# A change to a kernel

A Trainium2 kernel in raw Bass. Each change is traced through the code before it is run; then its result is given, and at the end why.

## The inputs

From the reference program:

~~~python
D_MODEL = 1024
BATCH = 1
SEQ = 256
DEPTH = 2
GRID_W = 64
CTX_LEN = 256
N_MIXERS = 3
N_MOD = 9
D_FF = 2816
MACARON_W = 0.5
NORM_EPS = 1e-6
NEG_INF = -1e9
DA_HEADS = 8
DA_HEAD_DIM = 64
DA_Q_BLOCK = 128
ROPE_BASE = 10000.0
ROPE_PAIRS = DA_HEAD_DIM // 4
NA_HEADS = 16
NA_HEAD_DIM = D_MODEL // NA_HEADS
NA_ROWS = 8
NA_COLS = 16
RW_HEAD = 64
RW_HEADS = D_MODEL // RW_HEAD
RW_DECAY_LORA = 64
RW_AAA_LORA = 64
RW_GATE_LORA = 160
RW_LN_EPS = 64e-5
RMS_EPS = 1e-6
Q_BLOCK = 128
MLA_HEADS = 4
MLA_NOPE = 64
MLA_ROPE = 32
MLA_V = 64
MLA_Q_LORA = 256
MLA_KV_LORA = 128
MLA_WIDTH = MLA_HEADS * MLA_V
ROPE_THETA = 10000.0
GDN_HEADS = 4
GDN_DK = 128
GDN_DV = 128
GDN_CONV = 4
GDN_CHUNK = 64
GDN_WIDTH = GDN_HEADS * GDN_DV
MOBA_HEADS = 4
MOBA_DH = 64
MOBA_BLOCK = 256
MOBA_TOPK = 3
MOBA_WIDTH = MOBA_HEADS * MOBA_DH
T5_BUCKETS = 32
T5_MAX_DIST = 2048
MIX_WIDTH = MLA_WIDTH + GDN_WIDTH + MOBA_WIDTH
IN_COLS = sum(IN_SIZES)
_drawn_inputs = setup_inputs
def setup_inputs(seed=0):
    out = dict(first_inputs(seed))
    for name, value in second_inputs(seed + 1).items():
        if name != "x":
            out[name + "_2"] = value
    return out
def setup_inputs(seed=0):
    import zlib
    import numpy as np
    out = dict(_drawn_inputs(seed))
    spreads = {}
    factors = {'da_subln_g': 3.15,
     'na_rpb': 5.884,
     'norm_w_2': 6.126,
     'mla_q_norm_2': 8.0,
     'mla_kv_norm_2': 8.0,
     'gdn_norm_w_2': 8.0,
     't5_table_2': 3.663,
     'final_norm_w_2': 2.808}
    for name, (base, spread) in spreads.items():
        noise = np.random.default_rng([zlib.crc32(name.encode()), seed]).standard_normal(out[name].shape)
        drawn = base * np.exp(spread * noise) if base else spread * noise
        out[name] = __import__('jax').numpy.asarray(drawn.astype(out[name].dtype))
    for name, factor in factors.items():
        out[name] = (out[name] * factor).astype(out[name].dtype)
    return out
~~~

## The kernel

This version passes the check below. Parts that the changes do not touch are left out, as marked.

~~~python
from contextlib import ExitStack, contextmanager
import numpy as np
import concourse.bass as bass
from concourse import mybir
F32 = mybir.dt.float32
F32R = mybir.dt.float32r
ALU = mybir.AluOpType
ACT = mybir.ActivationFunctionType
AX = mybir.AxisListType
P = 128
D = 1024
DC = D // P
CTX, SEQ = 256, 256
T = CTX + SEQ
# ... lines 15 to 20 left out
SLOT = DC * 256
# ... lines 22 to 24 left out
GRID_W = 64
# ... lines 26 to 28 left out
RPB_R, RPB_C = 2 * NA_ROWS - 1, 2 * NA_COLS - 1
SPAN = (ROWS - 1) * RPB_C + GRID_W
# ... lines 31 to 38 left out
TAB = 384
# ... lines 40 to 105 left out
STAT_W = 112
FIRST_TABLES = CONST_COLS["ones"][1]
class Tally:
    def __init__(self):
        self.n, self.term = 0, None
    def up(self, k=1):
        self.n += k
        return self.now()
    def now(self):
        return self.n if self.term is None else self.term + self.n
# ... lines 116 to 118 left out
        self.first, self.count, self.turn = first, count, None
    def take(self):
        bank = self.first + self.n % self.count
# ... lines 122 to 128 left out
        before = [t.n for t, _ in tallies]
# ... lines 130 to 141 left out
def build(nc, A, out, const, tab_dram, rows_dram):
    with ExitStack() as ctx:
        def sb(name, shape):
            return ctx.enter_context(nc.sbuf_tensor(name, shape, F32))
        def sem(name):
            return ctx.enter_context(nc.semaphore(name))
        banks = ctx.enter_context(nc.psum_tensor("banks", [P, 8, 512], F32))
        psum = [banks[:, b, :] for b in range(8)]
        hT = sb("hT", [P, DC, T])
        with nc.sbuf_tensor("scratch", [P, 2 * DC * T], F32) as scratch:
            pass
        uR = ctx.enter_context(nc.sbuf_tensor("uR", [P, 2, DC, T], F32R))
        with nc.sbuf_tensor("gR", [P, 2, F0, T], F32R) as gR:
            pass
        big = sb("big", [P, 24 * T])
        yT = sb("yT", [P, DC, T])
        wraw = sb("wraw", [P, 2, SLOT])
        wh = ctx.enter_context(nc.sbuf_tensor("wh", [P, 2, SLOT], F32R))
        wl = ctx.enter_context(nc.sbuf_tensor("wl", [P, 2, SLOT], F32R))
        cst = sb("cst", [P, CONSTS.shape[1]])
        vec = sb("vec", [P, 4, P])
# ... lines 163 to 168 stand in the diff
        half = sb("half", [P, 2, T])
        rootR = ctx.enter_context(nc.sbuf_tensor("rootR", [P, 2, 2 * TT], F32R))
        identR = ctx.enter_context(nc.sbuf_tensor("identR", [P, P], F32R))
        with nc.sbuf_tensor("ada_buf", [P, 768 + DC * ADA_N], F32) as ada_buf:
            pass
        brev = sb("brev", [P, 5, SEQ])
        prob = sb("prob", [P, 2, 2, T])
        probT = sb("probT", [P, 2, TT, P])
        maskb = sb("maskb", [P, 2, SEQ])
        probn = sb("probn", [P, 2, T])
        negm = sb("negm", [P, 2, 2, 2])
        rsum = sb("rsum", [P, 2, 2, 2])
        t5w = sb("t5w", [33, 5])
        galog = sb("galog", [P, LAYERS, 2, GH])
        gs = sb("gs", [P, 16, GN])
# ... lines 184 to 187 left out
        sc = sb("silu_c", [P, DC, 32])
# ... lines 189 to 196 left out
        HH = NA_H // 2
        yfree = yT[:, :, :].rearrange("p a b -> p (a b)")[:, 0:3 * HH * SPAN].rearrange("p (h n) -> p h n", h=3 * HH)
# ... lines 199 to 260 left out
        V_C, V_CC, V_NW = 96, 104, 112
# ... lines 262 to 271 left out
        w_lo = sem("w_lo")
        ada_full = sem("ada_full")
        fill_in = [sem(f"fill_in{j}") for j in range(2)]
        ada_rows = sem("ada_rows")
# ... lines 276 to 281 left out
        w_half = sem("w_half")
        n0_half = sem("n0_half")
        sums_full = sem("sums_full")
# ... lines 285 to 297 left out
        vec_step = sem("vec_step")
# ... lines 299 to 304 left out
        sq_ready = sem("sq_ready")
# ... lines 306 to 377 left out
        sq2_ready = sem("sq2_ready")
        p_ready = sem("p_ready")
# ... lines 380 to 412 left out
        HY = {0: (0, 256), 1: (256, 160), 2: (416, 256), **{3 + b: (672 + 256 * b, 256) for b in range(8)},
# ... lines 414 to 448 left out
        def last(l, order, *toks):
# ... lines 450 to 471 left out
                        take((l, *tok), "g", taken, len(taken))
            return plan, uses
        HP, HB_USES = hy_products()
        FIN_BANKS = ((0, 1), (7, 2))
        HY_DIAGS = [tok for tok in HY_DVE if tok[0] in ("Di", "Md", "Fd")]
        HY_STATS = [tok for tok in HY_DVE if tok[0] in ("St", "Ms", "Fs")]
# ... lines 478 to 484 stand in the diff
        FILLS = {"ffn00": 2, "da": 1, "ffn01": 2, "ffn10": 2, "na": 1}
        ADA_MID_FIRST, ADA_MID = 16, 4
        DA_PIECE, DA_TURNS, NA_TURN = 4, (4, 12), 4
        DA_STEPS = range(-8, 38)
        OUT_STEP = 30
        def da_unit(n):
            g, i = divmod(n + 8, 8)
            return (g, i) if g < 4 else (4, None)
        def da_rot(n):
            g, i = da_unit(n)
            first = 4 if g == 0 else 2
            return (0, 2, 1, 3)[i - first] if i is not None and first <= i < first + 4 else None
# ... lines 497 to 557 left out
        for st in run:
# ... lines 559 to 568 left out
        def _(sp):
# ... lines 570 to 577 left out
            def block_in(s, pairs):
                b = nblk.now()
                if not isinstance(b, int) or b >= 2:
                    sp.wait_ge(w_lo, b - 1)
                nblk.up()
                for dst, src in pairs:
                    sp.dma_start(dst, src).then_inc(w_in[s], 16)
            def stream(n, parts):
# ... lines 586 to 590 left out
                if nblk.n == 0:
# ... lines 592 to 596 left out
                    first = 1
                else:
                    first = 0
# ... lines 600 to 616 left out
            for st in run:
                if st.startswith("ffn"):
# ... lines 619 to 621 left out
                    for k0, kc in ((0, F0), (F0, FC - F0)):
                        def gates(s, b, k0=k0):
# ... lines 624 to 634 left out
                elif st == "na":
                    w = A["na_w_in"][0].rearrange("(k p) n -> p k n", p=P)
                    base = A["na_rpb"][0, 0, 0, 0:1]
                    def tables(hh):
                        for t in range(2):
                            for rr in range(2):
                                r = 2 * t + 1 - rr
                                at_ = base.offset + (hh * HH * RPB_R + NA_ROWS - 1 - r) * RPB_C + NA_COLS - GRID_W
                                src = bass.AP(tensor=base.tensor, offset=at_, ap=[[1, GRID_W], [RPB_R * RPB_C, HH], [1, SPAN]])
                                sp.dma_start(rawb[t][hh][64 * rr:64 * rr + 64], src).then_inc(rawb_in[hh], 16)
                    for b in range(12):
# ... lines 646 to 651 left out
                        elif b == 7:
                            sp.wait_ge(line_out, 16)
                            src = bass.AP(tensor=tab_dram.tensor, offset=tab_dram.offset, ap=[[1, P], [TAB, 5], [1, SEQ]])
                            sp.dma_start(brev[:, :, :], src).then_inc(brev_in, 16)
                    stream(4, columns(A[st + "_w_out"][0].rearrange("(k p) n -> p k n", p=P), DC, 256))
                elif st.startswith("hy"):
                    l = int(st[2])
                    w = A["w_in_2"][l].rearrange("(k p) n -> p k n", p=P)
                    for n, blk in enumerate(HY_BLOCKS):
                        c0, width = HY[blk]
# ... lines 662 to 682 left out
        def wide(ap, m):
            return bass.AP(tensor=ap.tensor, offset=ap.offset, ap=[ap.ap[0], ap.ap[1], [0, m]])
        def shape_of(st):
            return (CTX, [1]) if st in ("ffn11", "na") else (0, [0, 1])
        def triple(st, k):
            return ring3[:, 0 if k == 0 else 1 + k % 2] if st.startswith("ffn") else bigc[:, 3 * k:3 * k + 3, :]
        SUB = {"ffn00": (0, 0), "da": (0, 1), "ffn01": (0, 2), "ffn10": (1, 0), "na": (1, 1), "ffn11": (1, 2)}
        ident, flip, ones, upto = c("ident"), c("flip"), c("ones"), c("upto")
        STEPS = MLA_QK ** -0.5
        @block.tensor
        def _(pe):
# ... lines 694 to 696 left out
            mm = nc.tensor.matmul
# ... lines 698 to 724 left out
            def bank(pool, frees):
                b, full, free = pool.take()
                if not (isinstance(free, int) and free == 0):
                    pe.wait_ge(frees[b - pool.first], free)
# ... lines 729 to 733 left out
            def stats(groups, nt):
                o = sbank()
                for g, parts in enumerate(groups):
                    for t in range(nt):
                        for k, a in enumerate(parts):
                            ins = mm(o[:, g * nt + t:g * nt + t + STAT_W], a[:, t * P:t * P + P], ones[:, 0:STAT_W],
                                     start=(k == 0), stop=(k == len(parts) - 1))
                ins.then_inc(small_full, 1)
            def spread(n, o=None, full=small_full):
                pe.wait_ge(diag_ready, tl["diag"].up())
                o = sbank() if o is None else o
                for t in range(n // P):
                    for j in range(2):
                        ins = mm(o[:, t * P:t * P + P], column(j, t), identR[:, :], start=(j == 0), stop=(j == 1))
                ins.then_inc(full, 1)
            def own_stats(c0):
                pe.wait_ge(sum_ready, tl["sum"].up())
                pe.wait_ge(sq_ready, tl["sq"].up(DC))
                stats([[normsum[:, c0:T], yT[:, DC - 1, c0:T]]], (T - c0) // P)
# ... lines 753 to 755 left out
            def last_sums():
                pe.wait_ge(sq_ready, tl["sq"].up(DC))
                stats([[yT[:, DC - 2, CTX:T], yT[:, DC - 1, CTX:T]]], SEQ // P)
            def prenorm():
                first_sums()
                last_sums()
# ... lines 762 to 786 stand in the diff
                if n == 2:
                    fill_mul(st, 0, o)
                spread(T - c0)
                if n == 2:
                    ada_turn(turned)
                if n:
# ... lines 793 to 799 left out
            def product_step(o, a, b, first, last):
                mm(o, a[0], b[0], start=first, stop=False)
                mm(o, a[0], b[1], start=False, stop=False)
                return mm(o, a[1], b[0], start=False, stop=last)
            def pair(os, w, rhs, waits):
                for k in range(DC):
                    pe.wait_ge(u_ready, waits[k])
                    ins = [product_step(os[j], both(w, k, slice(j * P, j * P + P)), rhs(k), k == 0, k == DC - 1)
                           for j in range(2)]
                return ins
            def together(os, ws, rhs, waits, rhs2=None):
                for k in range(DC):
                    pe.wait_ge(u_ready, waits[k])
                    ins = [product_step(o, both(ws[j // 2], k, slice(j % 2 * P, j % 2 * P + P)), (rhs2 if j == 2 and rhs2 else rhs)(k),
                                        k == 0, k == DC - 1) for j, o in enumerate(os)]
                return ins
            def weights(s, kc, width):
                pe.wait_ge(w_lo, tl["w"].up())
                return [w[:, s, 0:kc * width].rearrange("p (k n) -> p k n", k=kc) for w in (wh, wl)]
            def first_weights():
                w = weights(0, DC, 256)
                pe.wait_ge(w_half, tl["half"].up())
# ... lines 822 to 841 left out
            def da_heads():
# ... lines 843 to 858 left out
                for n in DA_STEPS:
# ... lines 860 to 881 left out
                    if h is not None:
                        pe.wait_ge(sq_ready, tl["sq"].up())
# ... lines 884 to 1026 left out
            def hybrid(l):
# ... lines 1028 to 1041 left out
                def four(o, pairs):
                    for h in range(GH):
                        parts = pairs(h)
                        for k, (a, b) in enumerate(parts):
                            ins = mm(o[:, h * P:h * P + P], a, b, start=(k == 0), stop=(k == len(parts) - 1))
                    ins.then_inc(hg_full, 1)
                def turned(o, src):
                    for h in range(GH):
                        ins = nc.tensor.transpose(o[:, h * P:h * P + P], src(h), ident)
                    ins.then_inc(hg_full, 1)
                for tok in HY_PE:
                    kind, *at_ = tok
                    if kind == "W":
                        n, j = at_
                        b = HY_BLOCKS.index(n)
                        width = HY[n][1]
                        if b == 0:
                            w[n] = weights(0, DC, width)
                            take("W", n)
                            for ins in pair([psum[b][:, 0:SEQ] for b in range(2)], w[n], lambda k: both(u2, k, slice(CTX, T)), [u0 + k + 1 for k in range(DC)]):
                                pass
# ... lines 1063 to 1070 stand in the diff
                                           [(both(u2, k, slice(CTX + j * P, CTX + j * P + P)), both(w[n], k), None)
                                            for k in range(DC)])
                        else:
                            a, e = {1: [(0, P), (64, 160)]}.get(n, [(0, P), (P, 2 * P)])[j]
                            ins = product3(o[0:e - a, j * SEQ:j * SEQ + SEQ],
                                           [(both(w[n], k, slice(a, e)), both(u2, k, slice(CTX, T)), None) for k in range(DC)])
                        if j:
                            ins.then_inc(hw_full, 1)
                    elif kind == "St":
                        g = at_[0]
                        pe.wait_ge(silu_set, last(l, HY_ACT, ("S", 3 + 2 * g), ("S", 4 + 2 * g)))
                        o = take(*tok)
                        for c_ in range(4):
                            for t in range(2):
                                src = qsq[:, c_, t * P:t * P + P] if g == 0 else hsq[:, 4 + c_, t * P:t * P + P]
                                ins = mm(o[:, 2 * c_ + t:2 * c_ + t + 1], src, ones[:, 0:1], start=True, stop=True)
                        ins.then_inc(hg_full, 1)
                    elif kind in ("Di", "Fd"):
# ... lines 1089 to 1091 left out
                        mm(o, ones, d, start=True, stop=True).then_inc(hg_full, 1)
                    elif kind == "T":
                        src, t = at_
                        if src == 4:
                            pe.wait_ge(qk_ready, last(l, HY_DVE, ("Sc", 1, 0), ("Sc", 1, 1)))
                        else:
                            pe.wait_ge(silu_set, last(l, HY_ACT, ("S", 7), ("S", 8)))
                        turned(take(*tok), lambda h: cvo[:, src + h, t * P:t * P + P])
                    elif kind == "Cu":
                        pe.wait_ge(gate_set, l + 1)
                        o = take(*tok)
                        mm(o[:, 0:GN], upto, gs[:, 9, :], start=True, stop=True).then_inc(hg_full, 1)
# ... lines 1104 to 1107 left out
                    elif kind == "KK":
                        t = at_[0]
                        pe.wait_ge(qk_ready, last(l, HY_DVE, ("Sc", 1, 0), ("Sc", 1, 1)))
                        four(take(*tok), lambda h: [(cvo[:, 4 + h, t * P:t * P + P], cvo[:, 4 + h, t * P:t * P + P])])
                    elif kind == "QK":
                        t = at_[0]
                        pe.wait_ge(qk_ready, last(l, HY_DVE, ("Sc", 0, 0), ("Sc", 0, 1), ("Sc", 1, 0), ("Sc", 1, 1)))
# ... lines 1115 to 1176 left out
                    elif kind == "Ms":
                        pe.wait_ge(we_done, last(l, HY_ACT, ("We", 0), ("We", 1)))
# ... lines 1179 to 1186 left out
                    elif kind == "Md":
# ... lines 1188 to 1190 left out
                        mm(o[:, 0:SEQ], ones, d[:, 0:SEQ], start=True, stop=True).then_inc(hg_full, 1)
# ... lines 1192 to 1212 left out
                    elif kind == "Mv":
# ... lines 1214 to 1217 left out
                        mm(o, ckv[:, t * P:t * P + P], wukv[:, :], start=True, stop=True).then_inc(hg_full, 1)
# ... lines 1219 to 1230 left out
                    elif kind == "As":
# ... lines 1232 to 1237 left out
                        else:
                            pe.wait_ge(we_done, last(l, HY_ACT, ("We", 12), ("We", 13)))
# ... lines 1240 to 1250 left out
                    elif kind == "At":
                        i = at_[0]
                        nt = items[i]["tile"] + 1
# ... lines 1254 to 1259 left out
                    elif kind == "Av":
                        i = at_[0]
                        it, t = items[i], items[i]["tile"]
                        if i < 4:
                            pe.wait_ge(mv_ready, last(l, HY_ACT, *[("Mv", kt) for kt in range(t + 1)]))
# ... lines 1265 to 1318 left out
            for st in run:
                c0, streams = shape_of(st)
                if st.startswith("ffn"):
                    u0 = tl["u"].n
                    tl["u"].up(DC * len(streams))
                    def gates(first, carries):
# ... lines 1325 to 1340 left out
                    for part, kc in enumerate((F0, FC - F0)):
# ... lines 1342 to 1347 left out
                        if st == run[0] and part == 1:
# ... lines 1349 to 1352 left out
                            mm(o[0:5, 0:TAB], t5w[:, :], c("hot")[0:33, :], start=True, stop=True).then_inc(small_full, 1)
# ... lines 1354 to 1371 left out
            def final_turn(b):
                pe.wait_ge(fin_in, b + 1)
                for t in range(2):
                    bank_ = FIN_BANKS[b // 2][t]
                    if b % 2 == 0:
                        pe.wait_ge(hb_free[bank_], HB_USES[bank_])
# ... lines 1378 to 1389 left out
        def _(act):
# ... lines 1391 to 1394 left out
            def do(ins, *signals):
                ins.then_inc(act_step, 1)
                act.wait_ge(act_step, own.up())
                for s in signals:
                    act.sem_inc(s, 1)
# ... lines 1400 to 1423 left out
            def squares(c0):
                for k in range(DC):
                    act.wait_ge(h_ready, tl["h"].up())
                    A_(yT[:, k, c0:T], hT[:, k, c0:T], ACT.Square).then_inc(sq_ready, 1)
# ... lines 1428 to 1435 left out
            def last_scaled(l, sub, streams):
                act.wait_ge(p_ready, tl["p"].up())
# ... lines 1438 to 1447 left out
            def lead(s, n=SLOT):
                act.wait_ge(gemm_full, gemm.now())
# ... lines 1450 to 1456 left out
            def lead_halves():
                b = tl["split"].n
                tl["split"].up()
                act.wait_ge(gemm_full, gemm.now())
# ... lines 1461 to 1549 left out
            def hybrid(l):
                for k in range(DC):
                    act.wait_ge(n_ready, tl["n"].up())
                    A_(uR[:, 0, k, CTX:T], yT[:, k, CTX:T], ACT.Copy).then_inc(uh_ready, 1)
# ... lines 1554 to 1561 left out
                for tok in HY_ACT:
# ... lines 1563 to 1613 left out
                    elif kind == "T":
                        src, t = at_
                        if src == 4:
                            act.wait_ge(conv_done, last(l, HY_DVE, ("C", 3), ("C", 4)))
# ... lines 1618 to 1647 left out
                    elif kind == "Mq":
                        p = at_[0]
                        o, free = product(hg_full, *tok)
                        do(A_(mq[0:MLA_QK, 2 * p:2 * p + 2, :], o[0:MLA_QK, :].rearrange("p (a n) -> p a n", a=2), ACT.Copy,
                              scale=STEPS), free, mq_ready)
# ... lines 1653 to 1672 left out
                    elif kind == "At":
                        i = at_[0]
                        nt = items[i]["tile"] + 1
# ... lines 1676 to 1685 left out
                    elif kind == "U":
                        k = at_[0]
                        act.wait_ge(hw_full, HP[l, "W", HY_BLOCKS[-1]][2])
                        if k == 0:
                            act.wait_ge(y_taken, last(l, HY_DVE, *[("Y", i) for i in range(4)]))
                        elif k == 6:
                            act.wait_ge(y_taken, last(l, HY_DVE, *[("Y", i) for i in range(4, 8)]))
                        else:
                            act.wait_ge(y_scaled, count(l, HY_DVE, "Fc", k // 2 - 1))
                        A_(uR[:, 0, k:k + 2, CTX:T], yc[:, k:k + 2, :], ACT.Copy).then_inc(uh_ready, 1)
# ... lines 1696 to 1707 left out
            for tile, r, src in rows:
                act.dma_start(vraw[r:r + src.shape[0], tile, :], src).then_inc(vec_in, 16)
# ... lines 1710 to 1729 left out
            for st in run:
                c0, streams = shape_of(st)
                if st in SUB:
                    l, sub = SUB[st]
# ... lines 1734 to 1738 left out
                if st.startswith("ffn"):
                    w = T - c0
                    one = "p (a n) -> p a n"
                    for part, kc in enumerate((F0, FC - F0)):
                        carries = st in ADA_STAGES
                        ada, n0 = [(tl["ada"], 1)] if carries else [], tl["ada"].n
                        with repeat(act, kc // 2, (gemm, 4), (own, 6 + len(ada)), (tl["g"], 2), (tl["gm"], 2), (tl["w0"], 32),
                                    (tl["w1"], 32), (tl["split"], 2), *ada) as i:
                            ada_load(carries, n0, i)
                            for s in range(2):
                                o, _ = product()
                                act.wait_ge(g_ready, tl["g"].now())
# ... lines 1751 to 1802 left out
        def _(pool):
            var = Tally()
            def root(n, a=0):
# ... lines 1806 to 1809 left out
            for st in run:
                c0, streams = shape_of(st)
# ... lines 1812 to 1831 left out
        def _(dve):
# ... lines 1833 to 1836 left out
            def do(ins, *signals):
                ins.then_inc(vec_step, 1)
                dve.wait_ge(vec_step, own.up())
                for s in signals:
                    dve.sem_inc(s, 1)
# ... lines 1842 to 1864 left out
            def stt(out_, in0, scalar, in1, op0=ALU.mult, op1=ALU.mult):
                return V.scalar_tensor_tensor(out=out_, in0=in0, scalar=scalar, in1=in1, op0=op0, op1=op1)
            def squares_sum(c0):
                for k in range(DC - 1):
                    dve.wait_ge(sq_ready, tl["sq"].up())
# ... lines 1870 to 1875 left out
            def own_variance(c0):
                nt, a = (T - c0) // P, 4 + c0 // P
# ... lines 1878 to 1884 left out
            def own_parts(c0):
                dve.wait_ge(root_ready, tl["root"].up())
# ... lines 1887 to 1891 left out
            def norm(to, c0, streams, k, rs):
                if to in SUB:
                    V.tensor_tensor(yT[:, k, c0:T], hT[:, k, c0:T], rs[:, 0:T - c0], ALU.mult).then_inc(n_ready, 1)
                else:
                    scale = vec[:, 0, V_NW + int(to[2]) * DC + k:V_NW + int(to[2]) * DC + k + 1]
                    stt(yT[:, k, CTX:T], hT[:, k, CTX:T], scale, rs[:, CTX - c0:T - c0]).then_inc(n_ready, 1)
            def low(to, streams, k):
# ... lines 1899 to 1902 left out
                V.tensor_tensor(uR[:, 1, k, a], yT[:, k, a], uR[:, 0, k, a].bitcast(F32),
                                ALU.subtract).then_inc(u_ready, len(streams))
            def first_norm(to, c0, streams):
                rs, free = product(small)
                for k in range(DC + 1):
                    if k < DC:
                        norm(to, c0, streams, k, rs)
                    if k:
                        low(to, streams, k - 1)
                dve.sem_inc(free, 1)
            def rest(s, n=SLOT):
                dve.wait_ge(w_hi, tl["split"].up())
                do(V.tensor_tensor(wl[:, s, 0:n], wraw[:, s, 0:n], wh[:, s, 0:n].bitcast(F32), ALU.subtract), w_lo)
            def rest_next():
                b = tl["split"].n
                if b < len(SIZES):
                    rest(b % 2, SIZES[b])
            def rest_part(b, j, by_columns, *signals, ready=None):
                if b < len(SIZES):
                    if j == 0 and ready is not None:
                        dve.wait_ge(*ready)
                    elif j == 0 or ready is not None:
                        dve.wait_ge(w_hi, tl["split"].up())
                    n = SIZES[b] // 2
                    def half_of(x):
                        x = x[:, b % 2, 0:2 * n]
                        return x.rearrange("p (k n) -> p k n", k=DC)[:, :, j * P:j * P + P] if by_columns else x[:, j * n:j * n + n]
                    do(V.tensor_tensor(half_of(wl), half_of(wraw), half_of(wh).bitcast(F32), ALU.subtract), *signals)
            def residual(st, c0, streams, chunk, to):
# ... lines 1932 to 1937 stand in the diff
                        do(V.tensor_tensor(total[:, :, c0:T], total[:, :, c0:T], triple(st, k)[:, :, c0:T], ALU.add))
                for k in range(DC - 1):
                    chunk(k)
                    if k:
                        summed(k - 1)
                    if st.startswith("ffn") and k < DC - 2:
                        rest_next()
                    dve.wait_ge(gy_ready, tl["gy"].up())
                    do(V.tensor_tensor(triple(st, k)[:, 2, c0:T], yT[:, k, c0:T], hT[:, k, c0:T], ALU.mult))
# ... lines 1947 to 1949 left out
                    if not st.startswith("ffn") and k % 2 == 1:
                        if k < DC - 3:
                            rest_next()
                        else:
                            b = tl["split"].n
                            rest_part(b, 0, False)
                early_half = None
                if st.startswith("ffn"):
                    b = tl["split"].n
# ... lines 1959 to 2000 stand in the diff
                    if k == DC - 1:
                        dve.wait_ge(gy_ready, tl["gy"].up())
                    V.tensor_tensor(yT[:, k, c0:T], yT[:, k, c0:T], r[:, 0:T - c0], ALU.mult).then_inc(vec_step, 1)
                    scaled.append(own.up())
                def add(k):
# ... lines 2006 to 2016 stand in the diff
                    norm(to, c0, streams, k, rs)
                    if k:
                        low(to, streams, k - 1)
                    if k + 1 < DC:
                        add(k + 1)
                    if k + 2 < DC:
                        scale(k + 2)
                low(to, streams, DC - 1)
                dve.sem_inc(free, 1)
# ... lines 2026 to 2032 stand in the diff
                V.tensor_tensor(uR[:, 1, k, c0:T], bigc[:, k, c0:T], uR[:, 0, k, c0:T].bitcast(F32),
                                ALU.subtract).then_inc(on_ready, 1)
            obank = [0]
            def da_heads():
                items = list(da_items())
                exp0, pv0 = tl["exp"].n, tl["pv"].n
                for n in DA_STEPS:
# ... lines 2040 to 2045 left out
                    if 0 <= n < len(items):
# ... lines 2047 to 2049 left out
                        do(stt(lams[:, 5:6], rsum[:, b, 1, 1:2], lams[:, 4:5], sums1[:, n:n + 1]))
                        if n >= 2:
                            dve.wait_ge(tr_full, n - 1)
                        do(stt(probn[:, b, 0:nk], prob[:, b, 1, 0:nk], lams[:, 5:6], prob[:, b, 0, 0:nk], ALU.mult, ALU.add),
                           probn_ready)
                    h = da_head(n, 5)
                    if h is not None:
                        slot, _, full = GA["spread", h]
                        dve.wait_ge(ga_full, full)
                        do(stt(bigc[:, h, :], bigc[:, h, :], lams[:, 6:7], psum[slot]), ga_free[slot], head_ready)
# ... lines 2060 to 2064 left out
                    if h is not None:
                        dve.wait_ge(root_ready, tl["root"].up())
# ... lines 2067 to 2099 left out
            def na_heads():
# ... lines 2101 to 2117 left out
                for m in NA_STEPS:
# ... lines 2119 to 2132 left out
                    if r == 0 and 0 <= p < 8:
                        dve.wait_ge(pv_done, pv0 + 2 * p + 2)
                        do(V.tensor_copy(bigc[:, p, CTX:T], psum[7][:, 0:SEQ]), o_taken, head_ready)
# ... lines 2136 to 2140 left out
                    if i is not None:
# ... lines 2142 to 2145 left out
                        if i in (1, 3, 7):
                            rest_next()
                    for p in range(8):
                        if m == max(25 + p, 4 * p + 7):
                            split_heads(p, CTX)
                tl["exp"].up(NA_N)
                tl["pv"].up(NA_N)
                obank[0] += 8
            def hybrid(l):
# ... lines 2155 to 2162 stand in the diff
                root0 = tl["root"].n
                tl["root"].up(len(HY_STATS))
                def product(full_sem, *key):
                    taken, _, full = HP[(l, *key)]
                    dve.wait_ge(full_sem, full)
                    return psum[taken[0]], hb_free[taken[0]]
                def by_head(o):
# ... lines 2170 to 2177 left out
                def statistics(o, free, means):
                    for a, e, at_, inv, eps in means:
                        do(V.tensor_scalar(stat[:, 0, a:e], o[:, at_:at_ + e - a], inv, eps, ALU.mult, ALU.add))
                    dve.sem_inc(free, 1)
                    dve.sem_inc(var_ready, 1)
                for tok in HY_DVE:
                    kind, *at_ = tok
                    if kind == "Re":
                        rest_next()
                    elif kind == "C":
                        n = at_[0]
                        dve.wait_ge(we_done, count(l, HY_ACT, "We", n))
                        for k in range(2 * (n - 3), 2 * (n - 3) + 2):
                            for j in range(CONV - 1):
                                a = (l * CONV + j) * 12 + k
                                do(stt(cvo[:, k, :], convin[:, k, j:j + SEQ], vec[:, 3, a:a + 1], cvo[:, k, :], ALU.mult, ALU.add))
# ... lines 2194 to 2204 left out
                    elif kind in ("Di", "Fd", "Md"):
                        a, nt, d = hy_diag(tok)
# ... lines 2207 to 2346 left out
                    elif kind == "Y":
# ... lines 2348 to 2351 left out
                        gate = (mgate if k < 2 else cgate)[:, k % 2, t * P:t * P + P]
                        do(V.tensor_tensor(yc[:, (0, 1, 6, 7)[k], t * P:t * P + P], o[:, 0:P], gate, ALU.mult), free, y_taken)
                    elif kind == "V":
                        k = at_[0]
                        dve.wait_ge(uh_ready, tl["uh"].up())
                        V.tensor_tensor(uR[:, 1, k:k + 2, CTX:T], yc[:, k:k + 2, :],
                                        uR[:, 0, k:k + 2, CTX:T].bitcast(F32), ALU.subtract).then_inc(u_ready, 1)
                    elif kind == "Ss":
                        b = at_[0]
                        dve.wait_ge(sq_ready, tl["sq"].up(4 if b == 1 else 2))
                        do(V.tensor_tensor(two(normsum), two(normsum), yT[:, 2 * b:2 * b + 2, CTX:T], ALU.add))
                        if b == 2:
                            tl["sq"].up(2)
                            dve.sem_inc(sum_ready, 1)
                    elif kind == "Oe":
                        b = at_[0]
                        x = hT[:, 2 * b:2 * b + 2, CTX:T]
                        if b == 0:
                            dve.wait_ge(hw_full, HP[l, "O", 0, 1][2])
                            do(V.tensor_tensor(x, x, banks[:, 0:2, 0:SEQ], ALU.add), hb_free[0], hb_free[1], h_ready, h_ready)
                        else:
                            o, free = product(hw_full, "O", b)
                            do(V.tensor_tensor(x, x, two(o), ALU.add), free, h_ready, h_ready)
                        if l == LAYERS - 1:
                            for k in (2 * b, 2 * b + 1):
                                do(V.tensor_scalar(bigc[:, k, CTX:T], hT[:, k, CTX:T], vec[:, 1, V_FIN + k:V_FIN + k + 1], None,
                                                   ALU.mult))
                            dve.sem_inc(fin_in, 1)
# ... lines 2380 to 2385 stand in the diff
            do(V.tensor_copy(identR[:, :], ident))
            for j, r in enumerate((128, 89, 72, 96)):
                do(V.tensor_copy(vec[:, j, 0:r], o[:, j * P:j * P + r]))
            dve.sem_inc(free, 1)
            dve.sem_inc(vec_ready, 1)
            for l in range(LAYERS):
                do(V.tensor_copy(mod[:, l], wide(vec[:, 1 + l, 0:N_MOD * DC], 2)))
            for k in range(DC):
                o, free = product()
                do(V.tensor_copy(hT[:, k, :], o[:, :]), free, h_ready)
# ... lines 2396 to 2398 left out
            for j in range(2):
                do(V.tensor_tensor_reduce(half[:, 0, 0:64], lamv[:, 128 * j:128 * j + 64],
                                          lamv[:, 128 * j + 64:128 * j + 128], 1.0, 0.0, ALU.mult, ALU.add,
# ... lines 2402 to 2406 left out
            do(V.tensor_scalar(lams[:, 4:5], lams[:, 4:5], -LAM_INIT, None, ALU.add))
            do(V.tensor_scalar(lams[:, 6:7], vec[:, 1, V_SUB:V_SUB + 1], 1.0 - LAM_INIT, None, ALU.mult))
            for b in range(2):
                rest_next()
            dve.sem_inc(w_half, 1)
# ... lines 2412 to 2414 left out
            for st in run:
                c0, streams = shape_of(st)
                to = run[run.index(st) + 1] if st != run[-1] else None
                if st == run[0]:
                    first_norm(st, c0, streams)
                if st.startswith("ffn"):
# ... lines 2421 to 2458 left out
                    def add(k):
                        if k == DC - 2 and st in ADA_STAGES:
                            ada_add()
                        o, free = product()
                        do(V.tensor_tensor(yT[:, k, c0:T], yT[:, k, c0:T], o[:, 0:w], ALU.add), free, y_added)
# ... lines 2464 to 2506 left out
~~~

## The check

Each version is built for the chip and then run in the instruction-level simulator with its race detector on. The run must end, and the outputs must be finite and agree with the reference within bounds. A version can fail by a data race, a semaphore race, a deadlock, NaN or inf, wrong values, a read of memory that it has not written, or a refusal by the build. The simulator fills memory that was never written with NaN and refuses most reads of bytes that still belong to an earlier tile.

## Change 1, to the kernel above

~~~diff
--- before.py
+++ after.py
@@ -163,6 +163,7 @@
         mod = sb("mod", [P, LAYERS, N_MOD * DC, 2])
         coefA = sb("coefA", [P, 6, DC, 2])
         coefG = sb("coefG", [P, 6, DC, 2])
+        gate2 = sb("gate2", [P, 2, 2])
         lams = sb("lams", [P, 8])
         warm = sb("warm", [P, 1])
         stat = sb("stat", [P, 2, 32])
@@ -478,7 +479,8 @@
         def hy_diag(tok):
             a = {"Di": lambda g, p: (8 * g + 4 * p, 4), "Md": lambda p: (16 + 2 * p, 2), "Fd": lambda p: (24 + 4 * p, 4)}[tok[0]](*tok[1:])
             return (*a, diags[HY_DIAGS.index(tok) % 2])
-        SUM_BANKS = (0, 1, 2)
+        SUM_BANKS = (0, 1)
+        HALF_W = STAT_W // 2
         STAGES = ["ffn00", "da", "ffn01", "ffn10", "na", "ffn11", "hy0", "hy1"]
         run = STAGES
         ADA_STAGES = ("ffn00", "ffn01")
@@ -762,25 +764,32 @@
                 spread(SEQ)
             def postnorm(st, c0):
                 total, last8 = triple(st, 0), triple(st, DC - 1)
+                l, sub = SUB[st]
                 assert gemm.n % gemm.count == 0
-                def column_sums(a, src, first):
+                def column_sums(bank_, at_, n, src, by, first, last):
                     for t in range((T - c0) // P):
-                        ins = mm(psum[SUM_BANKS[a]][:, t * P:t * P + STAT_W], src[:, a, c0 + t * P:c0 + t * P + P],
-                                 ones[:, 0:STAT_W], start=first and t == 0,
-                                 stop=not first and t == (T - c0) // P - 1)
+                        a = c0 + t * P
+                        ins = mm(psum[bank_][:, t * P + at_:t * P + at_ + n], src[:, a:a + P], by(a // CTX),
+                                 start=first and t == 0, stop=last and t == (T - c0) // P - 1)
                     return ins
+                def half_ones(s):
+                    return ones[:, 0:HALF_W]
+                def all_ones(s):
+                    return ones[:, 0:STAT_W]
+                def one_and_gate2(s):
+                    return wide(gate2[:, s, :], HALF_W)
+                def gate(s):
+                    return wide(coefG[:, 3 * l + sub, DC - 1, s:s + 1], STAT_W)
                 for b in SUM_BANKS:
                     pe.wait_ge(gemm_free[b], gemm.n // gemm.count)
                 pe.wait_ge(sum_ready, tl["sum"].up())
-                column_sums(0, total, True)
-                column_sums(2, total, True)
+                column_sums(0, 0, HALF_W, total[:, 0], half_ones, True, False)
+                column_sums(0, HALF_W, HALF_W, total[:, 1], half_ones, False, False)
                 pe.wait_ge(sq_ready, tl["sq"].up(DC))
-                column_sums(0, last8, False).then_inc(sums_full, 1)
-                column_sums(1, total, True)
+                column_sums(0, 0, STAT_W, last8[:, 0], one_and_gate2, False, True).then_inc(sums_full, 1)
+                column_sums(1, 0, STAT_W, total[:, 2], all_ones, True, False)
                 pe.wait_ge(p_ready, tl["p"].up())
-                column_sums(2, last8, False)
-                pe.wait_ge(sq2_ready, tl["sq2"].up(DC))
-                column_sums(1, last8, False).then_inc(sums_full, 1)
+                column_sums(1, 0, STAT_W, last8[:, 2], gate, False, True).then_inc(sums_full, 1)
                 spread(T - c0)
                 to, n = run[run.index(st) + 1], FILLS.get(st, 0)
                 o, turned = (psum[0], psum[1]) if to in ("da", "na") else (psum[6], psum[7])
@@ -1063,8 +1072,14 @@
                             ins.then_inc(hw_full, 1)
                             continue
                         if j == 0:
-                            w[n] = weights(b % 2, DC, width)
+                            if b == 1:
+                                pe.wait_ge(w_half, tl["half"].up())
+                                w[n] = [x[:, 1, 0:DC * width].rearrange("p (k n) -> p k n", k=DC) for x in (wh, wl)]
+                            else:
+                                w[n] = weights(b % 2, DC, width)
                             w["o"] = take("W", n)
+                        elif b == 1:
+                            weights(1, DC, width)
                         o = w["o"]
                         if n in (11, 14):
                             ins = product3(o[:, j * width:j * width + width],
@@ -1932,6 +1947,8 @@
                 l, sub = SUB[st]
                 nt, old = (T - c0) // P, 4 + c0 // P
                 total = triple(st, 0)
+                gates = coefG[:, 3 * l + sub, DC - 1, :]
+                do(V.tensor_tensor(gate2[:, :, 1], gates, gates, ALU.mult))
                 def summed(k):
                     dve.wait_ge(sq2_ready, tl["sq2"].up())
                     if k:
@@ -1959,42 +1976,27 @@
                     early_half = (n0_half, tl["half"].up())
                     rest_part(b, 0, False, ready=early_half)
                 chunk(DC - 1)
-                mine = triple(st, DC - 1)
-                for s in streams:
-                    a = slice(s * CTX, s * CTX + SEQ)
-                    do(stt(mine[:, 2, a], yT[:, DC - 1, a], coefG[:, 3 * l + sub, DC - 1, s:s + 1], hT[:, DC - 1, a]),
-                       *([p_ready] if s == streams[-1] else []))
+                do(V.tensor_tensor(triple(st, DC - 1)[:, 2, c0:T], yT[:, DC - 1, c0:T], hT[:, DC - 1, c0:T], ALU.mult), p_ready)
                 tl["sq"].up(DC)
-                dve.wait_ge(sq_ready, tl["sq"].now())
-                def square(s):
-                    a = slice(s * CTX, s * CTX + SEQ)
-                    g = coefG[:, 3 * l + sub, DC - 1, s:s + 1]
-                    do(V.tensor_scalar(mine[:, 1, a], mine[:, 0, a], g, g, ALU.mult, ALU.mult),
-                       *([sq2_ready] if s == streams[-1] else []))
-                square(streams[0])
-                tl["sq2"].up()
+                rest_part(b, 1, False, w_lo, ready=early_half)
+                b += 1
                 x, root = stat[:, 0, 20:20 + nt], stat[:, 1, 0:nt]
-                own_sq, gated_sq, gated_h = [psum[n][:, 0:nt * P].rearrange("p (t n) -> p t n", n=P)[:, :, 0] for n in SUM_BANKS]
+                own_sq, gated_sq, gated_h = [psum[n][:, 0:nt * P].rearrange("p (t n) -> p t n", n=P)[:, :, a]
+                                             for n, a in ((0, 0), (0, HALF_W), (1, 0))]
                 dve.wait_ge(sums_full, tl["sums"].up())
                 do(V.tensor_scalar(stat[:, 0, 0:nt], own_sq, 1.0 / D, EPS, ALU.mult, ALU.add), var_ready)
-                for s in streams[1:]:
-                    square(s)
-                rest_part(b, 1, False, w_lo, ready=early_half)
-                b += 1
+                do(V.tensor_copy(x, gated_sq))
+                rest_part(b, 0, True, w_half)
                 dve.wait_ge(root_ready, tl["root"].up())
                 two_parts(0, nt)
                 dve.wait_ge(sums_full, tl["sums"].up())
-                do(V.tensor_tensor(x, gated_sq, root, ALU.mult))
+                do(V.tensor_tensor(x, x, root, ALU.mult))
                 do(stt(x, gated_h, 2.0, x, ALU.mult, ALU.add))
                 do(V.tensor_tensor(x, x, root, ALU.mult))
                 do(stt(x, x, 1.0 / D, stat[:, 0, old:old + nt], ALU.mult, ALU.add))
                 do(V.tensor_scalar(stat[:, 0, old:old + nt], x, EPS, None, ALU.max), var_ready)
-                if to in SUB:
-                    rest_part(b, 0, True, w_half)
-                else:
-                    rest_part(b, 0, False)
-                if to not in SUB or to == "na":
-                    rest_part(b, 1, to in SUB, w_lo)
+                if to == "na":
+                    rest_part(b, 1, True, w_lo)
                 r, free = product(small)
                 scaled, added = [], []
                 def scale(k):
@@ -2006,11 +2008,11 @@
                     dve.wait_ge(vec_step, scaled[k])
                     V.tensor_tensor(hT[:, k, c0:T], hT[:, k, c0:T], yT[:, k, c0:T], ALU.add).then_inc(vec_step, 1)
                     added.append(own.up())
+                scale(0)
                 dve.wait_ge(root_ready, tl["root"].up())
                 two_parts(old, nt)
-                scale(0)
+                add(0)
                 scale(1)
-                add(0)
                 rs, free2 = product(small)
                 for k in range(DC):
                     dve.wait_ge(vec_step, added[k])
@@ -2026,7 +2028,7 @@
                 dve.sem_inc(free2, 1)
                 if FILLS.get(st) == 2:
                     ada_add(psum[1] if to in ("da", "na") else psum[7])
-                if to in SUB and to != "na":
+                if to != "na":
                     rest_part(b, 1, True, w_lo)
             def split_heads(k, c0):
                 dve.wait_ge(uh_ready, tl["uh"].up())
@@ -2155,8 +2157,10 @@
                 if l:
                     pair_variance()
                     own_parts(CTX)
-                    rest_next()
+                    b = tl["split"].n
+                    rest_part(b, 0, True, w_half)
                     first_norm("hy1", CTX, [1])
+                    rest_part(b, 1, True, w_lo)
                 dve.sem_inc(v_hyb, 1)
                 do(V.memset(convin[:, :, 0:PAD], 0.0))
                 items = list(hy_items())
@@ -2380,6 +2384,7 @@
             dve.sem_inc(g_ready, 2)
             do(V.memset(sc[:, :, :], 0.0))
             do(V.memset(lams[:, 7:8], -0.5))
+            do(V.memset(gate2[:, :, 0], 1.0))
             do(V.memset(t5w[0:32, 4:5], 0.0))
             do(V.memset(t5w[32:33, :], 1.0), t5_set)
             o, free = product(small)
~~~

### Trace

1. Hunks in order.
   - A new SBUF tensor `gate2` [P,2,2] is added.
   - `SUM_BANKS` shrinks to (0, 1), and `HALF_W` = 56.
   - PE `postnorm` now sums into banks 0 and 1 with moving operands `ones`, `gate2` and `coefG`. It drops the `sq2_ready` wait.
   - PE `hybrid` gives block b == 1 a `w_half` wait at j = 0 and a `w_lo` wait at j = 1.
   - DVE `residual` writes `gate2` at its start, drops the gated square and the `sq2_ready` increment, takes `gated_sq` into `x` early, moves the weight splits and reorders `scale`/`add`.
   - DVE `hybrid` for l = 1 replaces `rest_next()` by two halves around `first_norm`.
   - A memset of `gate2[:, :, 0]` is added at startup.

2. Is the bank 0 accumulation sound? Take c0 = 0, so t = 0..3.
   - The first call starts at t = 0 with `start=True`. It covers columns 0..55, then 128..183, 256..311 and 384..439.
   - The Trainium skill's PSUM page says the first flag clears the bits of the whole 2 KiB bank over the written quadrants, and that clear bits mean overwrite. M is 128, so all quadrants are covered.
   - The second call, `column_sums(0, HALF_W, HALF_W, total[:, 1], half_ones, False, False)`, writes 56..111 of each group. Those bits are clear, so it overwrites.
   - The third call writes 0..111 of each group and adds everywhere.
   - The last column is 3*128 + 111 = 495, below 512. No second start falls in the bank. Bank 1 has one start and one closing call, so the flags hold.

3. Is the arithmetic the same?
   - `wide(gate2[:, s, :], HALF_W)` has dims [P],[1,2],[0,56]: 56 ones, then 56 copies of g². Columns 0..55 gain the sum of y², and columns 56..111 gain the sum of g²y².
   - The old code squared with `g, g, ALU.mult, ALU.mult`, which is the same quantity.
   - For the cross term, DVE now writes y*h, and `gate(s)` supplies g as the moving operand; before, `stt` multiplied by g.
   - The stream is `by(a // CTX)`: a = 0, 128, 256, 384 gives s = 0, 0, 1, 1. With c0 = 256, both t give 1.
   - DVE reads columns 0 and 56 of bank 0 and column 0 of bank 1, which match.

4. Are the operands legal? Output is [P,112], or [P,56] for the two `half_ones` calls. The moving operand from `gate2` or `coefG` is [P,2,56] or [P,1,112], fp32 and 112 elements, with a zero step in the last dim. Dim 0 remains the partition step. The Trainium skill forbids later dims that leave the row, and step 0 does not. Element counts agree; whether the builder compares ranks is not printed. This is a small residual risk of refusal.

5. Who writes `gate2` before PE reads it?
   - Column 0 comes from the startup memset, inside `do`, which waits on `vec_step`.
   - Column 1 comes from `do(V.tensor_tensor(gate2[:, :, 1], gates, gates, ALU.mult))` at the head of `residual`. DVE goes on only after completion.
   - PE reads it after `sum_ready` and `sq_ready`. DVE's later `p_ready` cannot order the first `sums_full` group, but `sum_ready` can. Its increment in `residual` stands in omitted lines; by its role it follows `summed`, which is DVE work after the write.
   - The next stage's overwrite follows DVE's wait on `sums_full`, after PE's read.

6. Is `coefG` ready at the head of `residual`? Earlier it was read after `chunk(DC - 1)`. The writer is in omitted lines. Scaled y is consumed at k = 0 through `gy_ready`, so the stage's gates are needed from the first chunk onward; a DVE writer ahead of `residual` fits. An ACT or Pool writer whose wait came later would make this read race. The printed lines show no such writer, and this stays the main uncertainty.

7. Does the dropped `sq2_ready` count balance? DVE waits once per `summed(k)`, k = 0..6, which is 7. The removed increment was the eighth, and it was matched by the removed `tl["sq2"].up()`. PE's `up(DC)` wait is removed too. DVE's count therefore drops from 8 to 7, and PE no longer waits on it.
   - PE now reads `total[:, 1]` right after `sum_ready`. `summed` adds `total[:, :, c0:T]`, all three rows in one instruction, so row 1 is as finished as row 2, which PE already read there.
   - `last8[:, 0]` is covered by PE's own `sq_ready` wait, so DVE's removed wait protected only its own square.

8. Can PE overwrite or collide with banks DVE still reads?
   - After the first `sums_full`, PE moves to bank 1 while DVE reads bank 0.
   - Bank 0 is next written by `fill_mul(st, 0, o)` when `to` is "da", after the first `spread`, which waits `diag_ready`.
   - DVE issues `do(V.tensor_copy(x, gated_sq))` before `two_parts(0, nt)`, which supplies the parts that spread uses. Both bank 0 reads are complete by then.
   - `gated_h` in bank 1 is read before the second `two_parts`, and `ada_turn(turned)` comes after the second spread. Without the early copy, bank 0 would have been the hazard.
   - Bank 2 loses its `gemm_free` wait, but PE's `p_ready` wait follows DVE's `chunk(DC - 1)`, so later use of bank 2 is ordered behind those reads.

9. Do the moved splits deadlock?
   - After `rest_part(b, 1, False, w_lo, ...)`, `rest_part(b, 0, True, w_half)` waits `w_hi` for block b+1. Its load waits only for `w_lo` up to block b-1 (`sp.wait_ge(w_lo, b - 1)` with the index one higher needs b blocks), already satisfied.
   - ACT's `lead` waits `gemm_full`, finished by then, and `last_scaled` waits `p_ready`, already given. ACT's exact order is omitted, but roots are made on the Pool queue, so no printed ACT wait needs DVE's later work.

10. Do `w_half` and `w_lo` balance in the hybrid stages?
   - ffn11 to hy0 increments `w_half` once; hy1 increments it once in DVE `hybrid`. PE waits once per layer at b == 1, then waits `w_lo` through `weights(1, DC, width)` at j = 1. `w_lo` count per block remains one.
   - hy0 enters with two blocks split. For one shared token list of R `Re` entries, 2 + R + 1 + R must cover both layers' N blocks each, which makes R = N-1 with one guarded surplus. So the replaced `rest_next` is block 1, matching PE.
   - At j = 0, PE reads columns 0..127, which the by-column half j = 0 wrote. Only blocks 11 and 14 read the full width at j = 0; whether either is second in `HY_BLOCKS` is omitted.
   - PE's j = 1 needs `w_lo` after `first_norm`, which itself needs the earlier `spread` and ACT's `uh_ready`, which answers DVE's own `n_ready`, so no cycle appears.

11. Is `scale(0)` before `two_parts` safe? It needs only `r`, already taken. Its `vec_step` increment is counted by `own.up()`, so the following `do` waits cover it. `add(0)` waits `scaled[0]`, and the loop at k = 0 does `add(1)` after `scale(1)`, then `scale(2)`. At k = 6, `add(7)` follows `scale(7)` from k = 5.

12. Weighing: no certain fault appears. The riskiest new access is the early read of `coefG` into `gate2` with PE's use of it, closed by the `do` around that write and the `sum_ready` wait. Early bank 0 reuse is closed by the `tensor_copy` ahead of `two_parts`. Omitted lines leave some chance of a race or a half-split block 1; the forecast is a pass.

Verdict before the run: it passes the check (chance of passing: 79 in 100).

### Result

The version passed the check. It also gave the right result on a Trainium2 chip.

## Why change 1 passed

A near version failed with a data race:

~~~text
PsumBankConflict: PSUM bank conflict (core 0): PE WRITE(banks) and the earlier DVE READ(banks) both use PSUM bank 0, partitions 0-31, and nothing orders them: the earlier instruction is DVE instruction #186 and engine PE is only synchronized with DVE instructions through #185.
Prior Instruction I-16527 : DVE TensorTensor wait:S[sums_full]>=2 out=[dt.float32@stat_set+20:[[64, 128], [1, 4]]] in=[dt.float32@banks_set+56:[[4096, 128], [128, 4]], dt.float32@stat_set+32:[[64, 128], [1, 4]]] op=AluOpType.mult  update:S[vec_step]++1
[cut]
~~~

From that version to this one:

~~~diff
--- before.py
+++ after.py
@@ -1986,9 +1986,10 @@
                 dve.wait_ge(sums_full, tl["sums"].up())
                 do(V.tensor_scalar(stat[:, 0, 0:nt], own_sq, 1.0 / D, EPS, ALU.mult, ALU.add), var_ready)
+                do(V.tensor_copy(x, gated_sq))
                 rest_part(b, 0, True, w_half)
                 dve.wait_ge(root_ready, tl["root"].up())
                 two_parts(0, nt)
                 dve.wait_ge(sums_full, tl["sums"].up())
-                do(V.tensor_tensor(x, gated_sq, root, ALU.mult))
+                do(V.tensor_tensor(x, x, root, ALU.mult))
                 do(stt(x, gated_h, 2.0, x, ALU.mult, ALU.add))
                 do(V.tensor_tensor(x, x, root, ALU.mult))
~~~

The place most easily broken is PSUM bank 0. It now holds both the sum of squares and, from column `HALF_W`, the gated square; the old code kept the gated square in bank 1. When `to` is "da" or "na", `o, turned = (psum[0], psum[1])`, and `fill_mul(st, 0, o)` lets PE write bank 0 after the first `spread` and before the second. That fill has no wait in the printed lines on DVE's later work.

`do(V.tensor_copy(x, gated_sq))` keeps this right. It moves the gated square to SBUF directly after the first `sums_full`, and the later multiply reads `x`.

The near version read bank 0 in `do(V.tensor_tensor(x, gated_sq, root, ALU.mult))`, after the second `sums_full`. Its message shows that instruction: input `banks_set+56`, `wait:S[sums_full]>=2`, and PE synchronized only through DVE #185 while the read is #186. The message does not name the PE writer; a write after the first `spread` had begun, likely the fill into bank 0, fits (the turn goes to bank 1). The deciding rule, that PE and DVE accesses to one bank and quadrant must be ordered, is in the message and on the Trainium skill's PSUM page, which reports a hardware error for such collisions.

The trace in hindsight. The forecast was right. Step 8 decided it: it named the early copy as what protects bank 0, as the near run confirms. Step 10 rests on a guess about `Re` entries and block order, step 7 partly on left-out users of `sq2_ready`, step 9 on ACT's unseen order, and steps 5 and 6 on unseen lines for `sum_ready` and the `coefG` writer. Step 9's "roots are made on the Pool queue" is likewise inferred. The pass settles, for the checker, the doubts about operand rank, the `coefG` read and block 1's halves.

To carry over. When two results are packed into one PSUM bank, find the last read of each and the next matmul into that bank; a read that a later wait has delayed must be done, or copied out, before the signal that lets PE go on to that matmul, or PE must wait for it.
